# A change to a kernel

A Trainium2 kernel in Tile for eight cores. Each change is traced through the code before it is run; then its result is given, and at the end why.

## The inputs

From the reference program:

~~~python
D_MODEL = 1024
BATCH = 1
SEQ = 256
DEPTH = 1
HEAD_DIM = 64
A_HEADS = 8
B_HEADS = 8
N_SELF_HEADS = A_HEADS + B_HEADS
W_A = A_HEADS * HEAD_DIM
W_B = B_HEADS * HEAD_DIM
MOBA_BLOCK = 256
MOBA_TOPK = 3
MOBA_Q_CHUNK = 64
Q_BLOCK = 128
DSA_KV_RANK = 256
IDX_HEADS = 8
IDX_DIM = 32
DSA_TOPK = 256
REL_BUCKETS = 32
REL_MAX_DIST = 128
X_HEADS = 4
W_X = X_HEADS * HEAD_DIM
MEM_LEN = 256
N_GROUPS = 4
EXPERTS_PER_GROUP = 8
N_EXPERTS = N_GROUPS * EXPERTS_PER_GROUP
EXPERT_TOPK = 2
D_EXPERT = 512
MOE_BLOCK = 256
EPS = 1e-6
NEG = -1e30
OFF_AQ = 0
OFF_AK = OFF_AQ + W_A
OFF_AV = OFF_AK + W_A
OFF_BQ = OFF_AV + W_A
OFF_CKV = OFF_BQ + W_B
OFF_IQ = OFF_CKV + DSA_KV_RANK
OFF_IK = OFF_IQ + IDX_HEADS * IDX_DIM
OFF_IW = OFF_IK + IDX_DIM
OFF_GA = OFF_IW + IDX_HEADS
OFF_GB = OFF_GA + D_MODEL
IN_COLS = OFF_GB + D_MODEL
kernel_name = 'hybrid_moba_dsa_hmoe_block'
~~~

The reference program's inputs, by name, type and shape, before any split over the cores:

~~~text
x: bfloat16 [1, 256, 1024]
mem: bfloat16 [1, 256, 1024]
rel_bias: bfloat16 [32, 16]
final_norm: bfloat16 [1024]
norm_mix: bfloat16 [1, 1024]
w_in: bfloat16 [1, 1024, 4648]
ckv_norm: bfloat16 [1, 256]
w_uk: bfloat16 [1, 256, 512]
w_uv: bfloat16 [1, 256, 512]
w_oa: bfloat16 [1, 512, 1024]
w_ob: bfloat16 [1, 512, 1024]
w_out: bfloat16 [1, 1024, 1024]
norm_x: bfloat16 [1, 1024]
mem_norm: bfloat16 [1, 1024]
wq_x: bfloat16 [1, 1024, 256]
wk_x: bfloat16 [1, 1024, 256]
wv_x: bfloat16 [1, 1024, 256]
wo_x: bfloat16 [1, 256, 1024]
norm_moe: bfloat16 [1, 1024]
w_group: bfloat16 [1, 1024, 4]
b_group: bfloat16 [1, 4]
w_router: bfloat16 [1, 1024, 32]
b_router: bfloat16 [1, 32]
w1: bfloat16 [1, 32, 1024, 512]
w3: bfloat16 [1, 32, 1024, 512]
w2: bfloat16 [1, 32, 512, 1024]
~~~

## The kernel

This version passes the check below. Parts that the changes do not touch are left out, as marked.

~~~python
import math
import numpy as np
import ml_dtypes
from concourse import mybir
import concourse.bass as bass
DBG = None
EPS = 1e-6
BF = mybir.dt.bfloat16
F32 = mybir.dt.float32
OP = mybir.AluOpType
ACTF = mybir.ActivationFunctionType
AX = mybir.AxisListType.X
NEG = -1e30
def input_shard_spec():
    e = (None, ("core_a", "core_b", "hbm"), None, None)
    return {"w1": e, "w3": e, "w2": e, "mem": (None, ("core_a", "core_b", "hbm"), None)}
def _t5(dist):
    n = np.maximum(dist, 0)
    nf = np.maximum(n, 1).astype(np.float32)
    large = 16 + (np.log(nf / np.float32(16)) / math.log(8) * 16).astype(np.int32)
    return np.where(n < 16, n, np.minimum(large, 31))
def _consts():
# ... lines 23 to 32 left out
        for c in range(2):
            bm2[p, c, c * 2 + p // 64] = 0.125
    f["BM2"] = bm2.reshape(128, 8)
    f["iota32p"] = np.tile(np.arange(1, 33, dtype=np.float32), (128, 1))
    f["iota32"] = np.tile(np.arange(32, dtype=np.float32), (128, 1))
    b = {}
    b["identb"] = np.eye(128, dtype=np.float32)
    b["U"] = np.triu(np.ones((128, 128), np.float32), 1)
    es = np.zeros((128, 16), np.float32)
    es[np.arange(128), np.arange(128) % 16] = 1
    b["Es"] = es
    oh = np.zeros((33, 512), np.float32)
    d = 255 - np.arange(512)
    bk = _t5(d)
    for j in range(512):
# ... lines 48 to 51 left out
    def pack(dct, dt):
        off, o = {}, 0
        for k, v in dct.items():
            off[k] = (o, v.shape[1])
            o += v.shape[1]
        return np.concatenate(list(dct.values()), 1).astype(dt), off
    return pack(f, np.float32), pack(b, ml_dtypes.bfloat16), oh.astype(ml_dtypes.bfloat16)
def kernel(tc, ins, outs):
    nc = tc.nc
    v, s, g, t_ = nc.vector, nc.scalar, nc.gpsimd, nc.tensor
# ... lines 62 to 68 left out
    RG = [list(range(8))]
    def dbg(n, ap):
        if DBG is not None:
            DBG(n, ap)
    with tc.sbuf_pool(name="sb", bufs=1) as pool, tc.psum_pool(name="ps", bufs=8) as pp, tc.tile_pool(
        name="dr", bufs=1, space=bass.MemoryType.DRAM
    ) as dp:
        def T(shape, dt, name, tag=None, bufs=1):
            if tag is None:
                return pool.tile(shape, dt, name=name)
            return pool.tile(shape, dt, name=name, tag=tag, bufs=bufs)
        def PS(n, dt=F32):
            p = pp.tile([128, 512], F32, name=n, tag="b", bufs=8)
            return p if dt is F32 else p.bitcast(dt)
        def mm(out, lhsT, rhs, start, stop, tp=None):
            t_.matmul(out, lhsT, rhs, start=start, stop=stop, tile_position=tp, skip_group_check=True)
        r_ck = T([128, 8, 128], BF, "r_ck")
        r_k = T([128, 8, 32], F32, "r_k")
        r_gg = T([128, 8, 64], F32, "r_gg")
        r_km = T([128, 8, 64], F32, "r_km")
        r_vm = T([128, 2, 512], BF, "r_vm")
        r_M = T([128, 2, 256], BF, "r_M")
        r_O = T([128, 8, 64], BF, "r_O")
        r_H = T([128, 2, 1024], BF, "r_H")
        r_G = T([128, 2, 64], BF, "r_G")
        r_P = T([128, 2, 1024], BF, "r_P")
        r_F = T([128, 2, 1024], BF, "r_F")
        s.preload_act_table_set("natural_log_exp_and_others")
        chain = []
        def ld(dst, src, depth=2):
            ins_ = nc.sync.dma_start(out=dst, in_=src)
            if len(chain) >= depth:
                tc.add_manual_dep(
                    ins_.ins,
                    chain[-depth].ins.name,
                    mybir.DependencyInfo(mybir.DependencyClass.Sync, mybir.DependencyReason.DATA),
                    reason="pace",
                )
            chain.append(ins_)
        def wv(k, *idx):
            w = ins[k][0]
            for a in idx:
                w = w[a]
            return w.rearrange("(c p) f -> p c f", p=128)
        pid = nc.sync.partition_id()
# ... lines 114 to 123 left out
        ones = T([128, 128], F32, "ones")
# ... lines 125 to 136 left out
        g.dma_start(out=OHt[:], in_=oh_d[:])
        g.dma_start(out=gr[40:42, :], in_=ins["ckv_norm"][0].rearrange("(c p) -> c p", p=128))
        for i, k in enumerate(("norm_x", "mem_norm", "norm_moe")):
            g.dma_start(out=gr[8 + i * 8 : 16 + i * 8, :], in_=ins[k][0].rearrange("(c p) -> c p", p=128))
        g.dma_start(out=gr[32:40, :], in_=ins["final_norm"][:].rearrange("(c p) -> c p", p=128))
        win = wv("w_in")
        wi = T([128, 8, 296], BF, "wi", "wi")
        xo = T([32, 1024], BF, "xo", "r32", 2)
        CM = T([32, 256], F32, "CM")
        ld(wi[:], win[:, :, 2304:2600])
        for a in range(2):
            nc.sync.dma_start(out=xo[a * 16 : a * 16 + 16, :], in_=ins["x"][0, bass.ds(pid * 16 + a * 128, 16), :])
        x = T([128, 2, 1024], BF, "x", "x", 1)
        ld(x[:], ins["x"][0].rearrange("(a q) f -> q a f", q=128))
        wck = T([128, 8, 256], BF, "wck", "wck", 1)
        ld(wck[:], win[:, :, 2048:2304])
        for a in range(2):
            nc.sync.dma_start(out=CM[a * 16 : a * 16 + 16, :], in_=cm_d[bass.ds(pid * 16 + a * 128, 16), :])
        wh = T([128, 8, 256], BF, "wh", "wh", 1)
        for j in (3, 0, 1, 2):
            ld(wh[:, :, j * 64 : j * 64 + 64], win[:, :, bass.ds(pid * 64 + 512 * j, 64)], 3)
        wu = T([128, 2, 128], BF, "wu")
        for j, k in enumerate(("w_uk", "w_uv")):
            ld(wu[:, :, j * 64 : j * 64 + 64], wv(k)[:, :, bass.ds(pid * 64, 64)], 4)
        def cfx(k):
            o, n = cfo[k]
            return cf[:, o : o + n]
        def cbx(k):
            o, n = cbo[k]
            return cb[:, o : o + n]
        ident, identb = cfx("ident"), cbx("identb")
# ... lines 168 to 173 left out
        AP16 = dict(repeat="R (a p) f -> S (R p) a f", sizes={"a": 2, "p": 16})
        with cc_cm as cc, ms_cm:
            sem = list(cc.sems)
            def xchg(i, dst, src, sizes=None, **kw):
                inc = cc.remote_dma_broadcast_einops(dst[:], src, remote_sem=sem[i], sizes=sizes, **kw)
                cc.wait_inc(sem[i], inc, acquire=[dst[:]])
            def rsq(out, in_, scale=1.0):
                n = out.shape[0]
                s.activation(out, in_, ACTF.Ln, bias=c_eps[0:n, 0:1], scale=scale)
                s.activation(out, out, ACTF.Exp, scale=-0.5)
            def sigm(out, z):
                s.activation(z, z, ACTF.Exp, scale=-1.0)
                s.activation(z, z, ACTF.Ln, bias=c_eps[:, 1:2])
                s.activation(out, z, ACTF.Exp, scale=-1.0)
            def bc(ap, shape, d):
                return ap.unsqueeze(d).to_broadcast(shape)
            pg = PS("pg", BF)
# ... lines 191 to 210 left out
            gd = dp.tile([128, 2, 384], BF, name="gd")
# ... lines 212 to 232 left out
            pxs = []
            def x_tr(b2):
                px = PS("px", BF)
                for b in range(2):
                    for a in range(2):
                        t_.transpose(
                            px[:, b * 256 + a * 128 : b * 256 + a * 128 + 128],
                            x[:, a, (b2 * 2 + b) * 128 : (b2 * 2 + b) * 128 + 128],
                            identb,
                        )
                pxs.append(px)
            def x_hi(B):
                s.mul(xs[:, B, 0, :], pxs[B // 2][:, B % 2 * 256 : B % 2 * 256 + 256], gT0[:, B : B + 1])
            def x_lo(B):
                pv = pxs[B // 2][:, B % 2 * 256 : B % 2 * 256 + 256]
                v.scalar_tensor_tensor(xs[:, B, 1, :], pv, gT0[:, B : B + 1], xs[:, B, 0, :], OP.mult, OP.subtract)
            x_tr(0)
            x_hi(0)
            x_hi(1)
            x_lo(0)
            pq = PS("pq")
            for blk in range(2):
                for i in range(16):
                    b, hl = i // 2, i % 2
                    mm(pq[:, blk * 32 : blk * 32 + 32], wi[:, b, blk * 128 : blk * 128 + 128], xso[:, b, hl, :], i == 0, i == 15)
            pw = PS("pw")
            for i in range(16):
                b, hl = i // 2, i % 2
                for r in range(4):
                    mm(pw[r * 32 : r * 32 + 32, 0:8], xso[:, b, hl, :], wi[:, b, 288:296], i == 0, i == 15, (0, 32 * r))
            qi = T([128, 2, 32], F32, "qi")
            s.copy(qi[:], pq[:, 0:64].rearrange("p (c t) -> p c t", c=2))
            Qbd = T([128, 2, 4, 32], F32, "Qbd")
            for c in range(2):
                v.tensor_tensor(Qbd[:, c], bc(qi[:, c], [128, 4, 32], 1), bc(cfx("BM"), [128, 4, 32], 2), OP.mult)
            wcol = T([128, 2, 4], F32, "wcol")
            v.tensor_tensor(wcol[:], pw[:, 0:8].rearrange("p (c h) -> p c h", c=2), bc(cfx("BM"), [128, 2, 4], 1), OP.mult)
            wc = T([128, 2], F32, "wc")
            v.tensor_reduce(wc[:], wcol[:], AX, OP.add)
            x_tr(1)
            x_hi(2)
            x_hi(3)
            x_lo(1)
            rr = T([128, 2, 256], F32, "rr", "t2", 4)
            kv_ = r_k[:].rearrange("p r (a q) -> p a r q", a=2)
            pS = []
            for c in range(2):
                psS = PS("psS")
                mm(psS[:, 0:256], Qbd[:, c].rearrange("p h t -> p (h t)"), kv_, True, True)
                pS.append(psS)
            x_tr(2)
            v.tensor_scalar(rr[:, 0, :], pS[0][:, 0:256], 0.0, wc[:, 0:1], OP.max, OP.mult)
            x_lo(2)
            v.tensor_scalar(rr[:, 1, :], pS[1][:, 0:256], 0.0, wc[:, 1:2], OP.max, OP.mult)
            pss = PS("pss")
            for c in range(2):
                mm(pss[0:32, 0:256], cfx("E"), rr[:, c, :], c == 0, c == 1)
            x_tr(3)
            for B in range(4, 8):
                x_hi(B)
            for B in (3, 4, 5):
                x_lo(B)
            sc = T([32, 256], F32, "sc")
            v.tensor_tensor(sc[:], pss[0:32, 0:256], CM[:], OP.add)
            rstd = T([128, 2], F32, "rstd")
            s.activation(junk[:], x[:, 0, :], ACTF.Square, scale=1.0 / 32, accum_out=rstd[:, 0:1])
            pc = PS("pc")
            for c in range(2):
                for i in range(16):
                    b, hl = i // 2, i % 2
                    mm(pc[:, c * 32 : c * 32 + 32], wck[:, b, c * 128 : c * 128 + 128], xso[:, b, hl, :], i == 0, i == 15)
            pg1 = PS("pg1", BF)
            t_.transpose(pg1[:, 0:64], gr[:], identb[0:64, 0:64])
            gT = T([128, 64], F32, "gT")
            ck = T([128, 2, 32], F32, "ck")
            m8 = T([32, 8], F32, "m8")
            for r in range(8):
                v.max(m8[:], sc[:])
                v.match_replace(sc[:], m8[:], sc[:], -2e30)
                if r == 0:
                    v.tensor_copy(gT[:], pg1[:, 0:64])
                    v.tensor_tensor(ck[:], pc[:, 0:64].rearrange("p (c t) -> p c t", c=2), bc(rBo[:], [128, 2, 32], 1), OP.mult)
                if r in (1, 2):
                    x_lo(5 + r)
            ck2 = T([128, 2, 32], F32, "ck2")
            s.activation(ck2[:], ck[:], ACTF.Square)
            s.activation(junk[:], x[:, 1, :], ACTF.Square, scale=1.0 / 32, accum_out=rstd[:, 1:2])
            rsq(rstd[:], rstd[:])
            mk = T([32, 256], BF, "mk")
            v.tensor_scalar(mk[:], sc[:], -1.5e30, NEG, OP.is_ge, OP.mult)
            g.tensor_tensor(ck[:], ck[:], bc(gT[:, 40:42], [128, 2, 32], 2), OP.mult)
            wg = T([128, 2, 8, 128], BF, "wg", "wg", 1)
            for j in range(2):
                ld(wg[:, j], win[:, :, bass.ds(pid * 128 + 2600 + 1024 * j, 128)], 3)
            toe = T([128, 2, 2, 256], BF, "toe")
            gdo = gd[:]
            for j in range(2):
# ... lines 330 to 334 left out
            nc.sync.dma_start(out=rbias[:, 4:36], in_=ins["b_router"][0:1, :].to_broadcast([32, 32]))
            mo = T([32, 1024], BF, "mo", "r32", 2)
            ld(mo[:], ins["mem"][0])
            wkv = T([128, 8, 512], BF, "wkv", "wkv", 1)
            for j, k in enumerate(("wk_x", "wv_x")):
                ld(wkv[:, :, j * 256 : j * 256 + 256], wv(k))
            WOt = [T([128, 4, 1024], BF, f"WO{i}", f"WO{i}") for i in range(2)]
            for i in range(2):
                for j, k in enumerate(("w_oa", "w_ob")):
                    ld(WOt[i][64 * j : 64 * j + 64], ins[k][0].rearrange("(h d) f -> d h f", d=64)[:, i * 4 : i * 4 + 4])
            wot = [T([128, 4, 1024], BF, f"wout{i}", f"wout{i}") for i in range(2)]
            for i in range(4):
                ld(wot[i // 2][:, i % 2 * 2 : i % 2 * 2 + 2], wv("w_out")[:, i * 2 : i * 2 + 2])
            wr = T([128, 8, 36], BF, "wr")
            wq = T([128, 8, 296], BF, "wq", "wi")[:, :, 0:256]
            wox = T([128, 2, 1024], BF, "wox", "wck")
            ld(wq[:], wv("wq_x"))
            ld(wox[:], wv("wo_x"))
            ld(wr[:, :, 0:4], wv("w_group"))
            ld(wr[:, :, 4:36], wv("w_router"), 3)
            pqq = PS("pqq")
            pkk = PS("pkk")
            pva = PS("pva")
            for b in range(8):
                mm(pqq[0:64, 0:256], wh[:, b, 0:64], xs[:, b, 0, :], b == 0, b == 7, (0, 0))
                mm(pqq[64:128, 0:256], wh[:, b, 192:256], xs[:, b, 0, :], b == 0, False, (0, 64))
            pc2 = PS("pc2")
            for c in range(2):
                mm(pc2[:, 0:32], ones[:], ck2[:, c], c == 0, c == 1)
            for b in range(8):
                mm(pkk[0:64, 0:256], wh[:, b, 64:128], xs[:, b, 0, :], b == 0, b == 7, (0, 0))
                mm(pqq[64:128, 0:256], wh[:, b, 192:256], xs[:, b, 1, :], False, b == 7, (0, 64))
            prb = PS("prb")
            for a in range(2):
                mm(prb[:, a * 128 : a * 128 + 128], rstd[:, a : a + 1].to_broadcast([128, 128]), ident, True, True)
            rck = T([128, 32], F32, "rck")
            rsq(rck[:], pc2[:, 0:32], 1.0 / 256)
            rB = T([128, 256], F32, "rB")
            rB8 = T([128, 256], F32, "rB8")
            s.mul(rB8[:], prb[:, 0:256], 0.125)
            s.copy(rB[:], prb[:, 0:256])
            g.tensor_tensor(ck[:], ck[:], bc(rck[:], [128, 2, 32], 1), OP.mult)
            s_ck = T([128, 2, 2, 32], BF, "s_ck")
            g.tensor_copy(s_ck[:, :, 0, :], ck[:])
            g.tensor_tensor(s_ck[:, :, 1, :], ck[:], s_ck[:, :, 0, :], OP.subtract)
            xchg(0, r_ck, s_ck[:].rearrange("p c l t -> p (c l t)"), repeat="R p f -> S p R f")
            qf = T([128, 256], F32, "qf", "t1", 8)
            kf = T([128, 256], F32, "kf", "t1", 8)
            qa = T([64, 256], BF, "qa")
            ka = T([64, 256], BF, "ka")
# ... lines 385 to 396 left out
            for a in range(2):
                s.mul(vA[:, a, :], pva[:, a * 64 : a * 64 + 64], rstd[:, a : a + 1])
            s_gg = T([128, 8, 2, 2, 16], F32, "s_gg", "t2", 4)
            zs = []
            def gate_mm(j):
                pga = PS("pga")
                for i in range(16):
                    b, hl = i // 2, i % 2
                    mm(pga[:, 0:256], wg[:, j, b, :], xs[:, b, hl, :], i == 0, i == 15)
                z = T([128, 256], F32, f"z{j}", "t1", 8)
                s.copy(z[:], pga[:, 0:256])
                zs.append(z)
            def gate_z(j):
                z = zs[j]
                g.tensor_tensor(z[:], z[:], rB[:], OP.mult)
                g.tensor_scalar(z[:], z[:], -44.0, None, OP.max)
            def gate_act(j):
                sigm(s_gg[:, :, j].rearrange("p s a q -> p a s q"), zs[j][:].rearrange("p (a s q) -> p a s q", a=2, s=8))
            gate_mm(0)
            s_O = T([128, 8, 2, 2, 16], BF, "s_O")
            pls = {}
            for a in (1, 0):
                n = 128 * (a + 1)
                pl = pls[0, a] = PS("pl")
                mm(pl[:, 0:n], identb, toe[:, 0, a, 0:n], True, False)
                mm(pl[:, 0:n], qa[:, a * 128 : a * 128 + 128], ka[:, 0:n], False, True)
# ... lines 423 to 443 left out
            def sm_max(j, a):
                n = 128 * (a + 1)
                pl = pls[j, a]
                nm = T([128, 1], F32, f"nm{j}{a}")
                v.tensor_reduce(nm[:], pl[:, 0:n], AX, OP.max, negate=True)
                P = T([128, 256], BF if j == 0 else F32, f"P{j}{a}", "P", 2)
                sm = T([128, 1], F32, f"sm{j}{a}")
                s.activation(P[:, 0:n], pl[:, 0:n], ACTF.Exp, bias=nm[:], accum_out=sm[:])
                Ps[j, a] = (P, sm)
            def sm_norm(j, a):
                P, sm = Ps[j, a]
                n = 128 * (a + 1)
                v.reciprocal(sm[:], sm[:])
                v.tensor_scalar(P[:, 0:n], P[:, 0:n], sm[:], None, OP.mult)
            PTs = {}
            def sm_tr(j, a):
                dt = BF if j == 0 else F32
                P, _ = Ps[j, a]
                if j not in PTs:
                    PTs[j] = T([128, 2, 256], dt, f"PT{j}", "t2", 4)
                pt = PS("pt", dt)
                n = 128 * (a + 1)
                for b in range(a + 1):
                    t_.transpose(pt[:, b * 128 : b * 128 + 128], P[:, b * 128 : b * 128 + 128], identb if j == 0 else ident)
                (s.copy if j == 0 else v.tensor_copy)(
                    PTs[j][:, 0 : a + 1, a * 128 : a * 128 + 128], pt[:, 0:n].rearrange("p (b t) -> p b t", b=a + 1)
                )
            def pv_out(j):
                sl = slice(64 * j, 64 * j + 64)
                vv = vA if j == 0 else vB
                po = PS("po")
                mm(po[sl, 0:256], vv[:, 0, :], PTs[j][:, 0, :], True, False, (0, 64 * j))
                mm(po[sl, 128:256], vv[:, 1, :], PTs[j][:, 1, 128:256], False, True, (0, 64 * j))
                pov = po[sl, 0:256].rearrange("p (a s q) -> p a s q", a=2, s=8)
                hi = s_O[sl, :, 0].rearrange("p s a q -> p a s q")
                s.copy(hi, pov)
                v.tensor_tensor(s_O[sl, :, 1].rearrange("p s a q -> p a s q"), pov, hi, OP.subtract)
            sm_max(0, 1)
            sm_max(0, 0)
            sm_norm(0, 1)
            sm_norm(0, 0)
            sm_tr(0, 1)
            sm_tr(0, 0)
            pv_out(0)
            gate_z(0)
            rmo = T([32, 1], F32, "rmo")
            s.activation(junk[0:32, :], mo[:], ACTF.Square, scale=1.0 / 32, accum_out=rmo[:])
            rsq(rmo[:], rmo[:])
            pmo = PS("pmo", BF)
            for b in range(8):
                t_.transpose(pmo[:, b * 32 : b * 32 + 32], mo[:, b * 128 : b * 128 + 128], identb[0:32, 0:32])
            moT = T([128, 8, 32], F32, "moT", "t1", 8)
            mos = T([128, 8, 2, 32], BF, "mos")
            v.tensor_tensor(moT[:], pmo[:, 0:256].rearrange("p (b t) -> p b t", b=8), bc(gT[:, 16:24], [128, 8, 32], 2), OP.mult)
            v.tensor_copy(mos[:, :, 0, :], moT[:])
            v.tensor_tensor(mos[:, :, 1, :], moT[:], mos[:, :, 0, :], OP.subtract)
            for a in (1, 0):
                n = 128 * (a + 1)
                mm(pls[1, a][:, 0:n], identb, r_M[:, a, 0:n], False, True)
            sm_max(1, 1)
            sm_max(1, 0)
            sm_norm(1, 1)
            sm_norm(1, 0)
            gate_act(0)
            gate_mm(1)
            gate_z(1)
            sm_tr(1, 1)
            sm_tr(1, 0)
            gate_act(1)
            xchg(1, r_gg, s_gg[:].rearrange("p s j a q -> p s (j a q)"), rearrange="R p S f -> S p R f")
            pv_out(1)
            xchg(5, r_O, s_O[:].rearrange("p s l a q -> p s (l a q)"), rearrange="R p S f -> S p R f")
            pkm = PS("pkm")
            mm(pkm[:, 128:160], rmo[:].to_broadcast([32, 128]), ident[0:32, 0:32], True, True)
            rmB = T([128, 32], F32, "rmB")
            s.copy(rmB[:], pkm[:, 128:160])
            for c in range(4):
                for i in range(16):
# ... lines 522 to 534 left out
            def mem_v():
                pvt = PS("pvt", BF)
                for l in range(2):
                    for c in range(2):
                        t_.transpose(pvt[0:32, (l * 2 + c) * 128 : (l * 2 + c) * 128 + 128], vhl[:, l, c, :], identb)
                s_vm = T([32, 512], BF, "s_vm")
                s.copy(s_vm[:], pvt[0:32, 0:512])
                xchg(3, r_vm, s_vm[:], **AP16)
            def moe_w(k, e, tag=None):
                shape = [128, 8, 512] if k != "w2" else [128, 4, 1024]
                w = T(shape, BF, f"{k}_{e}", tag)
                n = shape[1] // 4
                for hf in range(4):
                    ld(w[:, hf * n : hf * n + n], wv(k, e)[:, hf * n : hf * n + n], 3)
                return w
            W1, W3, W2 = [None] * 4, [None] * 4, [None] * 4
            W1[0], W3[0] = moe_w("w1", 0), moe_w("w3", 0)
            W1[1], W3[1] = moe_w("w1", 1), moe_w("w3", 1)
# ... lines 553 to 559 left out
            for hf in range(2):
# ... lines 561 to 567 left out
                H = slice(hf * 4, hf * 4 + 4)
# ... lines 569 to 578 left out
            def resid(w, src, nk, prev, out, go, nm, div):
# ... lines 580 to 583 left out
                for hf in range(2):
                    H = slice(hf * 4, hf * 4 + 4)
# ... lines 586 to 616 left out
            QX = T([128, 2, 4, 32], F32, "QX")
# ... lines 618 to 626 left out
            PX = T([128, 256], BF, "PX")
# ... lines 628 to 632 left out
            PXT = T([128, 2, 128], BF, "PXT")
# ... lines 634 to 702 left out
            v.tensor_copy(s_G[:, 0:32], gt[:, 0])
            v.tensor_tensor(s_G[:, 32:64], gt[:, 0], s_G[:, 0:32], OP.subtract)
            dbg("gates", gt[:, 0])
            xchg(7, r_G, s_G[:], **AP16)
            g4 = T([128, 2, 4], F32, "g4")
            v.tensor_copy(g4[:], r_G[:, :, bass.ds(pidv * 4, 4)])
            v.tensor_tensor(g4[:], g4[:], r_G[:, :, bass.ds(pidv * 4 + 32, 4)], OP.add)
            ind = T([128, 2, 4], F32, "ind")
            v.tensor_scalar(ind[:], g4[:], 0.0, None, OP.is_gt)
            indb = T([128, 2, 4], BF, "indb")
            v.tensor_copy(indb[:], ind[:])
# ... lines 714 to 719 left out
            def moe_round(first):
# ... lines 721 to 724 left out
                XT = T([128, 8, 128], BF, "XT", "x", 1)
# ... lines 726 to 741 left out
                Gt = T([128, 256], BF, "Gt", "Gt")
                s.copy(Gt[:], pG[:, 0:256])
                p1_, p3_ = PS("pz1"), PS("pz3")
                pys = [PS("py0"), PS("py1")]
                sg = T([128, 512], F32, "sg", "sg")
                act = T([128, 512], BF, "act", "act")
                actT = T([128, 4, 128], BF, "actT", "actT")
                Y = T([128, 1024], BF, "Y", "wck", 1)
                pA = PS("pA", BF)
                for pr in range(2):
# ... lines 752 to 758 left out
                    v.tensor_tensor(act[sl, :], sg[sl, :], p3_[sl, :], OP.mult)
                    for fb in range(4):
                        t_.transpose(pA[:, fb * 128 + pr * 64 : fb * 128 + pr * 64 + 64], act[sl, fb * 128 : fb * 128 + 128], identb[sl, sl])
                    pAv = pA[:, 0:512].rearrange("p (f k) -> p f k", f=4)[:, :, sl]
                    v.tensor_copy(actT[:, :, sl], pAv)
                    for nh in range(2):
                        for fb in range(4):
                            for e in es2:
                                mm(pys[nh][e * 32 : e * 32 + 32, :], actT[:, fb, e * 32 : e * 32 + 32], W2[e][:, fb, nh * 512 : nh * 512 + 512], fb == 0, fb == 3, (0, e * 32))
                        eng = s.copy if nh else v.tensor_copy
                        eng(Y[sl, nh * 512 : nh * 512 + 512], pys[nh][sl, :])
                for a in range(2):
                    for nh in range(2):
                        po = PS("pout")
                        mm(po[:], Gt[:, a * 128 : a * 128 + 128], Y[:, nh * 512 : nh * 512 + 512], True, True)
# ... lines 774 to 795 left out
            for a in range(2):
                inc = cc.remote_dma_broadcast_einops(r_P[:, a, :], s_P[:, a, :], remote_sem=sem[8 if a == 0 else 11], rearrange="R (S p) f -> S (R p) f")
                cc.wait_inc(sem[8 if a == 0 else 11], inc, acquire=[r_P[:, a, :]])
            p3 = PS("p3")
            for a in range(2):
                for nb in range(8):
                    mm(p3[:, nb * 32 + a * 16 : nb * 32 + a * 16 + 16], r_P[:, a, nb * 128 : nb * 128 + 128], cbx("Es"), True, True)
            x3 = T([128, 8, 32], F32, "x3")
            v.tensor_tensor(x3[:], p3[:, 0:256].rearrange("p (b t) -> p b t", b=8), x2[:], OP.add)
            dbg("x3", x3[:])
            sq3 = T([128, 8, 32], F32, "sq3", "t1", 8)
            s.activation(sq3[:], x3[:], ACTF.Square, scale=1.0 / 32)
            pr3 = PS("pr3")
            sr3 = T([128, 32], F32, "sr3")
            v.tensor_reduce(sr3[:], sq3[:].rearrange("p b t -> p t b"), AX, OP.add)
            mm(pr3[:, 0:32], ones[:], sr3[:], True, True)
            rb3 = T([128, 32], F32, "rb3")
            rsq(rb3[:], pr3[:, 0:32])
            x3g = T([128, 8, 32], F32, "x3g", "t1", 8)
            g.tensor_tensor(x3g[:], x3[:], gT[:, 32:40].unsqueeze(2).to_broadcast([128, 8, 32]), OP.mult)
            ob = T([128, 8, 32], BF, "ob")
            v.tensor_tensor(ob[:], x3g[:], rb3[:].unsqueeze(1).to_broadcast([128, 8, 32]), OP.mult)
            pf = PS("pf", BF)
            for b in range(8):
                t_.transpose(pf[0:32, b * 128 : b * 128 + 128], ob[:, b, :], identb)
            s_F = T([32, 1024], BF, "s_F", "r32", 2)
            ov = outs[0][0].rearrange("(a q) f -> q a f", q=128)
            for hf in range(2):
                H = slice(hf * 512, hf * 512 + 512)
                (v.tensor_copy if hf else s.copy)(s_F[:, H], pf[0:32, H])
                inc = cc.remote_dma_broadcast_einops(r_F[:, :, H], s_F[:, H], remote_sem=sem[10 + 2 * hf], **AP16)
                cc.wait_inc(sem[10 + 2 * hf], inc, acquire=[r_F[:, :, H]])
                nc.sync.dma_start(out=ov[:, :, H], in_=r_F[:, :, H])
~~~

## The check

Each version is built for the chip and then run in the instruction-level simulator with its race detector on. The run must end, and the outputs must be finite and agree with the reference within bounds. A version can fail by a data race, a semaphore race, a deadlock, NaN or inf, wrong values, a read of memory that it has not written, or a refusal by the build. The simulator fills memory that was never written with NaN and refuses most reads of bytes that still belong to an earlier tile. Tile gives a tile its slot at its first write; tiles of one tag take their slots in the order in which the code first writes them, while other ready work may be reordered; a deadlock over slots is found when the kernel is built.

## Change 1, to the kernel above

~~~diff
--- before.py
+++ after.py
@@ -33,14 +33,16 @@
         for c in range(2):
             bm2[p, c, c * 2 + p // 64] = 0.125
     f["BM2"] = bm2.reshape(128, 8)
+    f["M32"] = (np.arange(128)[:, None] % 32 == np.arange(128)[None, :] % 32).astype(np.float32)
     f["iota32p"] = np.tile(np.arange(1, 33, dtype=np.float32), (128, 1))
     f["iota32"] = np.tile(np.arange(32, dtype=np.float32), (128, 1))
     b = {}
     b["identb"] = np.eye(128, dtype=np.float32)
     b["U"] = np.triu(np.ones((128, 128), np.float32), 1)
-    es = np.zeros((128, 16), np.float32)
-    es[np.arange(128), np.arange(128) % 16] = 1
-    b["Es"] = es
+    es = np.zeros((128, 2, 32), np.float32)
+    for a in range(2):
+        es[np.arange(128), a, a * 16 + np.arange(128) % 16] = 1
+    b["Es"] = es.reshape(128, 64)
     oh = np.zeros((33, 512), np.float32)
     d = 255 - np.arange(512)
     bk = _t5(d)
@@ -95,16 +97,21 @@
         r_F = T([128, 2, 1024], BF, "r_F")
         s.preload_act_table_set("natural_log_exp_and_others")
         chain = []
-        def ld(dst, src, depth=2):
+        def ld(dst, src, cap=768):
+            kb = dst.size() * 2 // 1024
+            out_, i = kb, len(chain) - 1
+            while i >= 0 and out_ + chain[i][1] <= cap:
+                out_ += chain[i][1]
+                i -= 1
             ins_ = nc.sync.dma_start(out=dst, in_=src)
-            if len(chain) >= depth:
+            if i >= 0:
                 tc.add_manual_dep(
                     ins_.ins,
-                    chain[-depth].ins.name,
+                    chain[i][0].ins.name,
                     mybir.DependencyInfo(mybir.DependencyClass.Sync, mybir.DependencyReason.DATA),
                     reason="pace",
                 )
-            chain.append(ins_)
+            chain.append((ins_, kb))
         def wv(k, *idx):
             w = ins[k][0]
             for a in idx:
@@ -139,6 +146,9 @@
         for i, k in enumerate(("norm_x", "mem_norm", "norm_moe")):
             g.dma_start(out=gr[8 + i * 8 : 16 + i * 8, :], in_=ins[k][0].rearrange("(c p) -> c p", p=128))
         g.dma_start(out=gr[32:40, :], in_=ins["final_norm"][:].rearrange("(c p) -> c p", p=128))
+        fnB = T([128, 256], BF, "fnB")
+        for c in range(4):
+            g.dma_start(out=fnB[c * 32 : c * 32 + 32, :], in_=ins["final_norm"][c * 256 : c * 256 + 256].unsqueeze(0).to_broadcast([32, 256]))
         win = wv("w_in")
         wi = T([128, 8, 296], BF, "wi", "wi")
         xo = T([32, 1024], BF, "xo", "r32", 2)
@@ -154,10 +164,10 @@
             nc.sync.dma_start(out=CM[a * 16 : a * 16 + 16, :], in_=cm_d[bass.ds(pid * 16 + a * 128, 16), :])
         wh = T([128, 8, 256], BF, "wh", "wh", 1)
         for j in (3, 0, 1, 2):
-            ld(wh[:, :, j * 64 : j * 64 + 64], win[:, :, bass.ds(pid * 64 + 512 * j, 64)], 3)
+            ld(wh[:, :, j * 64 : j * 64 + 64], win[:, :, bass.ds(pid * 64 + 512 * j, 64)])
         wu = T([128, 2, 128], BF, "wu")
         for j, k in enumerate(("w_uk", "w_uv")):
-            ld(wu[:, :, j * 64 : j * 64 + 64], wv(k)[:, :, bass.ds(pid * 64, 64)], 4)
+            ld(wu[:, :, j * 64 : j * 64 + 64], wv(k)[:, :, bass.ds(pid * 64, 64)])
         def cfx(k):
             o, n = cfo[k]
             return cf[:, o : o + n]
@@ -246,10 +256,14 @@
             def x_lo(B):
                 pv = pxs[B // 2][:, B % 2 * 256 : B % 2 * 256 + 256]
                 v.scalar_tensor_tensor(xs[:, B, 1, :], pv, gT0[:, B : B + 1], xs[:, B, 0, :], OP.mult, OP.subtract)
+            def x_lop(B):
+                pv = pxs[B // 2][:, B % 2 * 256 : B % 2 * 256 + 256]
+                xf = T([128, 256], F32, f"xf{B}", "t1", 8)
+                s.mul(xf[:], pv, gT0[:, B : B + 1])
+                g.tensor_tensor(xs[:, B, 1, :], xf[:], xs[:, B, 0, :], OP.subtract)
             x_tr(0)
             x_hi(0)
             x_hi(1)
-            x_lo(0)
             pq = PS("pq")
             for blk in range(2):
                 for i in range(16):
@@ -260,6 +274,12 @@
                 b, hl = i // 2, i % 2
                 for r in range(4):
                     mm(pw[r * 32 : r * 32 + 32, 0:8], xso[:, b, hl, :], wi[:, b, 288:296], i == 0, i == 15, (0, 32 * r))
+            pc = PS("pc")
+            def ckv_mm(c):
+                for i in range(16):
+                    b, hl = i // 2, i % 2
+                    mm(pc[:, c * 32 : c * 32 + 32], wck[:, b, c * 128 : c * 128 + 128], xso[:, b, hl, :], i == 0, i == 15)
+            ckv_mm(0)
             qi = T([128, 2, 32], F32, "qi")
             s.copy(qi[:], pq[:, 0:64].rearrange("p (c t) -> p c t", c=2))
             Qbd = T([128, 2, 4, 32], F32, "Qbd")
@@ -269,10 +289,6 @@
             v.tensor_tensor(wcol[:], pw[:, 0:8].rearrange("p (c h) -> p c h", c=2), bc(cfx("BM"), [128, 2, 4], 1), OP.mult)
             wc = T([128, 2], F32, "wc")
             v.tensor_reduce(wc[:], wcol[:], AX, OP.add)
-            x_tr(1)
-            x_hi(2)
-            x_hi(3)
-            x_lo(1)
             rr = T([128, 2, 256], F32, "rr", "t2", 4)
             kv_ = r_k[:].rearrange("p r (a q) -> p a r q", a=2)
             pS = []
@@ -280,50 +296,61 @@
                 psS = PS("psS")
                 mm(psS[:, 0:256], Qbd[:, c].rearrange("p h t -> p (h t)"), kv_, True, True)
                 pS.append(psS)
-            x_tr(2)
+            ckv_mm(1)
+            x_lo(0)
+            x_tr(1)
+            x_hi(2)
             v.tensor_scalar(rr[:, 0, :], pS[0][:, 0:256], 0.0, wc[:, 0:1], OP.max, OP.mult)
-            x_lo(2)
             v.tensor_scalar(rr[:, 1, :], pS[1][:, 0:256], 0.0, wc[:, 1:2], OP.max, OP.mult)
+            ck = T([128, 2, 32], F32, "ck")
+            v.tensor_tensor(ck[:], pc[:, 0:64].rearrange("p (c t) -> p c t", c=2), bc(rBo[:], [128, 2, 32], 1), OP.mult)
             pss = PS("pss")
             for c in range(2):
                 mm(pss[0:32, 0:256], cfx("E"), rr[:, c, :], c == 0, c == 1)
-            x_tr(3)
-            for B in range(4, 8):
-                x_hi(B)
-            for B in (3, 4, 5):
-                x_lo(B)
+            ck2 = T([128, 2, 32], F32, "ck2")
+            s.activation(ck2[:], ck[:], ACTF.Square)
+            x_hi(3)
+            x_lo(1)
+            pc2 = PS("pc2")
+            for c in range(2):
+                mm(pc2[:, 0:32], ones[:], ck2[:, c], c == 0, c == 1)
             sc = T([32, 256], F32, "sc")
             v.tensor_tensor(sc[:], pss[0:32, 0:256], CM[:], OP.add)
-            rstd = T([128, 2], F32, "rstd")
-            s.activation(junk[:], x[:, 0, :], ACTF.Square, scale=1.0 / 32, accum_out=rstd[:, 0:1])
-            pc = PS("pc")
-            for c in range(2):
-                for i in range(16):
-                    b, hl = i // 2, i % 2
-                    mm(pc[:, c * 32 : c * 32 + 32], wck[:, b, c * 128 : c * 128 + 128], xso[:, b, hl, :], i == 0, i == 15)
             pg1 = PS("pg1", BF)
             t_.transpose(pg1[:, 0:64], gr[:], identb[0:64, 0:64])
             gT = T([128, 64], F32, "gT")
-            ck = T([128, 2, 32], F32, "ck")
+            v.tensor_copy(gT[:], pg1[:, 0:64])
+            x_tr(2)
+            rck = T([128, 32], F32, "rck")
+            rsq(rck[:], pc2[:, 0:32], 1.0 / 256)
+            g.tensor_tensor(ck[:], ck[:], bc(gT[:, 40:42], [128, 2, 32], 2), OP.mult)
+            g.tensor_tensor(ck[:], ck[:], bc(rck[:], [128, 2, 32], 1), OP.mult)
+            s_ck = T([128, 2, 2, 32], BF, "s_ck")
+            g.tensor_copy(s_ck[:, :, 0, :], ck[:])
+            g.tensor_tensor(s_ck[:, :, 1, :], ck[:], s_ck[:, :, 0, :], OP.subtract)
+            xchg(0, r_ck, s_ck[:].rearrange("p c l t -> p (c l t)"), repeat="R p f -> S p R f")
+            for B in (4, 5):
+                x_hi(B)
+            x_tr(3)
+            for B in (6, 7):
+                x_hi(B)
+            for B in range(2, 6):
+                x_lop(B)
             m8 = T([32, 8], F32, "m8")
             for r in range(8):
                 v.max(m8[:], sc[:])
                 v.match_replace(sc[:], m8[:], sc[:], -2e30)
-                if r == 0:
-                    v.tensor_copy(gT[:], pg1[:, 0:64])
-                    v.tensor_tensor(ck[:], pc[:, 0:64].rearrange("p (c t) -> p c t", c=2), bc(rBo[:], [128, 2, 32], 1), OP.mult)
-                if r in (1, 2):
-                    x_lo(5 + r)
-            ck2 = T([128, 2, 32], F32, "ck2")
-            s.activation(ck2[:], ck[:], ACTF.Square)
-            s.activation(junk[:], x[:, 1, :], ACTF.Square, scale=1.0 / 32, accum_out=rstd[:, 1:2])
-            rsq(rstd[:], rstd[:])
             mk = T([32, 256], BF, "mk")
             v.tensor_scalar(mk[:], sc[:], -1.5e30, NEG, OP.is_ge, OP.mult)
-            g.tensor_tensor(ck[:], ck[:], bc(gT[:, 40:42], [128, 2, 32], 2), OP.mult)
+            for B in (6, 7):
+                x_lo(B)
+            rstd = T([128, 2], F32, "rstd")
+            for a in range(2):
+                s.activation(junk[:], x[:, a, :], ACTF.Square, scale=1.0 / 32, accum_out=rstd[:, a : a + 1])
+            rsq(rstd[:], rstd[:])
             wg = T([128, 2, 8, 128], BF, "wg", "wg", 1)
             for j in range(2):
-                ld(wg[:, j], win[:, :, bass.ds(pid * 128 + 2600 + 1024 * j, 128)], 3)
+                ld(wg[:, j], win[:, :, bass.ds(pid * 128 + 2600 + 1024 * j, 128)])
             toe = T([128, 2, 2, 256], BF, "toe")
             gdo = gd[:]
             for j in range(2):
@@ -337,47 +364,41 @@
             ld(mo[:], ins["mem"][0])
             wkv = T([128, 8, 512], BF, "wkv", "wkv", 1)
             for j, k in enumerate(("wk_x", "wv_x")):
-                ld(wkv[:, :, j * 256 : j * 256 + 256], wv(k))
+                for b in range(2):
+                    ld(wkv[:, b * 4 : b * 4 + 4, j * 256 : j * 256 + 256], wv(k)[:, b * 4 : b * 4 + 4])
             WOt = [T([128, 4, 1024], BF, f"WO{i}", f"WO{i}") for i in range(2)]
             for i in range(2):
                 for j, k in enumerate(("w_oa", "w_ob")):
-                    ld(WOt[i][64 * j : 64 * j + 64], ins[k][0].rearrange("(h d) f -> d h f", d=64)[:, i * 4 : i * 4 + 4])
+                    for h in (0, 2):
+                        ld(WOt[i][64 * j : 64 * j + 64, h : h + 2], ins[k][0].rearrange("(h d) f -> d h f", d=64)[:, i * 4 + h : i * 4 + h + 2])
             wot = [T([128, 4, 1024], BF, f"wout{i}", f"wout{i}") for i in range(2)]
-            for i in range(4):
-                ld(wot[i // 2][:, i % 2 * 2 : i % 2 * 2 + 2], wv("w_out")[:, i * 2 : i * 2 + 2])
+            for i in range(8):
+                ld(wot[i // 4][:, i % 4], wv("w_out")[:, i])
             wr = T([128, 8, 36], BF, "wr")
             wq = T([128, 8, 296], BF, "wq", "wi")[:, :, 0:256]
             wox = T([128, 2, 1024], BF, "wox", "wck")
-            ld(wq[:], wv("wq_x"))
-            ld(wox[:], wv("wo_x"))
+            for i in range(2):
+                ld(wq[:, i * 4 : i * 4 + 4], wv("wq_x")[:, i * 4 : i * 4 + 4])
+            for i in range(2):
+                ld(wox[:, i], wv("wo_x")[:, i])
             ld(wr[:, :, 0:4], wv("w_group"))
-            ld(wr[:, :, 4:36], wv("w_router"), 3)
+            ld(wr[:, :, 4:36], wv("w_router"))
             pqq = PS("pqq")
             pkk = PS("pkk")
             pva = PS("pva")
             for b in range(8):
                 mm(pqq[0:64, 0:256], wh[:, b, 0:64], xs[:, b, 0, :], b == 0, b == 7, (0, 0))
                 mm(pqq[64:128, 0:256], wh[:, b, 192:256], xs[:, b, 0, :], b == 0, False, (0, 64))
-            pc2 = PS("pc2")
-            for c in range(2):
-                mm(pc2[:, 0:32], ones[:], ck2[:, c], c == 0, c == 1)
             for b in range(8):
                 mm(pkk[0:64, 0:256], wh[:, b, 64:128], xs[:, b, 0, :], b == 0, b == 7, (0, 0))
                 mm(pqq[64:128, 0:256], wh[:, b, 192:256], xs[:, b, 1, :], False, b == 7, (0, 64))
             prb = PS("prb")
             for a in range(2):
                 mm(prb[:, a * 128 : a * 128 + 128], rstd[:, a : a + 1].to_broadcast([128, 128]), ident, True, True)
-            rck = T([128, 32], F32, "rck")
-            rsq(rck[:], pc2[:, 0:32], 1.0 / 256)
             rB = T([128, 256], F32, "rB")
             rB8 = T([128, 256], F32, "rB8")
             s.mul(rB8[:], prb[:, 0:256], 0.125)
             s.copy(rB[:], prb[:, 0:256])
-            g.tensor_tensor(ck[:], ck[:], bc(rck[:], [128, 2, 32], 1), OP.mult)
-            s_ck = T([128, 2, 2, 32], BF, "s_ck")
-            g.tensor_copy(s_ck[:, :, 0, :], ck[:])
-            g.tensor_tensor(s_ck[:, :, 1, :], ck[:], s_ck[:, :, 0, :], OP.subtract)
-            xchg(0, r_ck, s_ck[:].rearrange("p c l t -> p (c l t)"), repeat="R p f -> S p R f")
             qf = T([128, 256], F32, "qf", "t1", 8)
             kf = T([128, 256], F32, "kf", "t1", 8)
             qa = T([64, 256], BF, "qa")
@@ -398,13 +419,16 @@
                 s.mul(vA[:, a, :], pva[:, a * 64 : a * 64 + 64], rstd[:, a : a + 1])
             s_gg = T([128, 8, 2, 2, 16], F32, "s_gg", "t2", 4)
             zs = []
-            def gate_mm(j):
-                pga = PS("pga")
-                for i in range(16):
+            pgas = {}
+            def gate_mm(j, lo=0, hi=16):
+                if lo == 0:
+                    pgas[j] = PS("pga")
+                for i in range(lo, hi):
                     b, hl = i // 2, i % 2
-                    mm(pga[:, 0:256], wg[:, j, b, :], xs[:, b, hl, :], i == 0, i == 15)
+                    mm(pgas[j][:, 0:256], wg[:, j, b, :], xs[:, b, hl, :], i == 0, i == 15)
+            def gate_cp(j):
                 z = T([128, 256], F32, f"z{j}", "t1", 8)
-                s.copy(z[:], pga[:, 0:256])
+                s.copy(z[:], pgas[j][:, 0:256])
                 zs.append(z)
             def gate_z(j):
                 z = zs[j]
@@ -413,6 +437,7 @@
             def gate_act(j):
                 sigm(s_gg[:, :, j].rearrange("p s a q -> p a s q"), zs[j][:].rearrange("p (a s q) -> p a s q", a=2, s=8))
             gate_mm(0)
+            gate_cp(0)
             s_O = T([128, 8, 2, 2, 16], BF, "s_O")
             pls = {}
             for a in (1, 0):
@@ -480,12 +505,30 @@
                 v.tensor_tensor(s_O[sl, :, 1].rearrange("p s a q -> p a s q"), pov, hi, OP.subtract)
             sm_max(0, 1)
             sm_max(0, 0)
+            gate_z(0)
+            for a in (1, 0):
+                n = 128 * (a + 1)
+                mm(pls[1, a][:, 0:n], identb, r_M[:, a, 0:n], False, True)
             sm_norm(0, 1)
             sm_norm(0, 0)
+            sm_max(1, 1)
+            sm_max(1, 0)
             sm_tr(0, 1)
             sm_tr(0, 0)
+            gate_mm(1, 0, 8)
+            sm_norm(1, 1)
+            sm_norm(1, 0)
             pv_out(0)
-            gate_z(0)
+            sm_tr(1, 1)
+            sm_tr(1, 0)
+            pv_out(1)
+            xchg(5, r_O, s_O[:].rearrange("p s l a q -> p s (l a q)"), rearrange="R p S f -> S p R f")
+            gate_mm(1, 8, 16)
+            gate_cp(1)
+            gate_act(0)
+            gate_z(1)
+            gate_act(1)
+            xchg(1, r_gg, s_gg[:].rearrange("p s j a q -> p s (j a q)"), rearrange="R p S f -> S p R f")
             rmo = T([32, 1], F32, "rmo")
             s.activation(junk[0:32, :], mo[:], ACTF.Square, scale=1.0 / 32, accum_out=rmo[:])
             rsq(rmo[:], rmo[:])
@@ -497,22 +540,6 @@
             v.tensor_tensor(moT[:], pmo[:, 0:256].rearrange("p (b t) -> p b t", b=8), bc(gT[:, 16:24], [128, 8, 32], 2), OP.mult)
             v.tensor_copy(mos[:, :, 0, :], moT[:])
             v.tensor_tensor(mos[:, :, 1, :], moT[:], mos[:, :, 0, :], OP.subtract)
-            for a in (1, 0):
-                n = 128 * (a + 1)
-                mm(pls[1, a][:, 0:n], identb, r_M[:, a, 0:n], False, True)
-            sm_max(1, 1)
-            sm_max(1, 0)
-            sm_norm(1, 1)
-            sm_norm(1, 0)
-            gate_act(0)
-            gate_mm(1)
-            gate_z(1)
-            sm_tr(1, 1)
-            sm_tr(1, 0)
-            gate_act(1)
-            xchg(1, r_gg, s_gg[:].rearrange("p s j a q -> p s (j a q)"), rearrange="R p S f -> S p R f")
-            pv_out(1)
-            xchg(5, r_O, s_O[:].rearrange("p s l a q -> p s (l a q)"), rearrange="R p S f -> S p R f")
             pkm = PS("pkm")
             mm(pkm[:, 128:160], rmo[:].to_broadcast([32, 128]), ident[0:32, 0:32], True, True)
             rmB = T([128, 32], F32, "rmB")
@@ -545,7 +572,7 @@
                 w = T(shape, BF, f"{k}_{e}", tag)
                 n = shape[1] // 4
                 for hf in range(4):
-                    ld(w[:, hf * n : hf * n + n], wv(k, e)[:, hf * n : hf * n + n], 3)
+                    ld(w[:, hf * n : hf * n + n], wv(k, e)[:, hf * n : hf * n + n])
                 return w
             W1, W3, W2 = [None] * 4, [None] * 4, [None] * 4
             W1[0], W3[0] = moe_w("w1", 0), moe_w("w3", 0)
@@ -704,6 +731,12 @@
             v.tensor_tensor(s_G[:, 32:64], gt[:, 0], s_G[:, 0:32], OP.subtract)
             dbg("gates", gt[:, 0])
             xchg(7, r_G, s_G[:], **AP16)
+            px2 = PS("px2")
+            for b in range(8):
+                c = b // 2
+                mm(px2[c * 32 : c * 32 + 32, b % 2 * 128 : b % 2 * 128 + 128], x2[:, b, :], ident, True, True, (0, c * 32))
+            x2q = T([128, 256], F32, "x2q")
+            s.copy(x2q[:], px2[:, 0:256])
             g4 = T([128, 2, 4], F32, "g4")
             v.tensor_copy(g4[:], r_G[:, :, bass.ds(pidv * 4, 4)])
             v.tensor_tensor(g4[:], g4[:], r_G[:, :, bass.ds(pidv * 4 + 32, 4)], OP.add)
@@ -743,7 +776,7 @@
                 s.copy(Gt[:], pG[:, 0:256])
                 p1_, p3_ = PS("pz1"), PS("pz3")
                 pys = [PS("py0"), PS("py1")]
-                sg = T([128, 512], F32, "sg", "sg")
+                sg = T([128, 512], F32, "sg", "t2", 4)
                 act = T([128, 512], BF, "act", "act")
                 actT = T([128, 4, 128], BF, "actT", "actT")
                 Y = T([128, 1024], BF, "Y", "wck", 1)
@@ -761,10 +794,11 @@
                         t_.transpose(pA[:, fb * 128 + pr * 64 : fb * 128 + pr * 64 + 64], act[sl, fb * 128 : fb * 128 + 128], identb[sl, sl])
                     pAv = pA[:, 0:512].rearrange("p (f k) -> p f k", f=4)[:, :, sl]
                     v.tensor_copy(actT[:, :, sl], pAv)
-                    for nh in range(2):
-                        for fb in range(4):
+                    for fb in range(4):
+                        for nh in range(2):
                             for e in es2:
                                 mm(pys[nh][e * 32 : e * 32 + 32, :], actT[:, fb, e * 32 : e * 32 + 32], W2[e][:, fb, nh * 512 : nh * 512 + 512], fb == 0, fb == 3, (0, e * 32))
+                    for nh in range(2):
                         eng = s.copy if nh else v.tensor_copy
                         eng(Y[sl, nh * 512 : nh * 512 + 512], pys[nh][sl, :])
                 for a in range(2):
@@ -798,31 +832,26 @@
                 cc.wait_inc(sem[8 if a == 0 else 11], inc, acquire=[r_P[:, a, :]])
             p3 = PS("p3")
             for a in range(2):
-                for nb in range(8):
-                    mm(p3[:, nb * 32 + a * 16 : nb * 32 + a * 16 + 16], r_P[:, a, nb * 128 : nb * 128 + 128], cbx("Es"), True, True)
-            x3 = T([128, 8, 32], F32, "x3")
-            v.tensor_tensor(x3[:], p3[:, 0:256].rearrange("p (b t) -> p b t", b=8), x2[:], OP.add)
-            dbg("x3", x3[:])
-            sq3 = T([128, 8, 32], F32, "sq3", "t1", 8)
-            s.activation(sq3[:], x3[:], ACTF.Square, scale=1.0 / 32)
+                for c in range(4):
+                    mm(p3[c * 32 : c * 32 + 32, 0:256], cbx("Es")[:, a * 32 : a * 32 + 32], r_P[:, a, c * 256 : c * 256 + 256], a == 0, a == 1, (0, c * 32))
+            x3 = T([128, 256], F32, "x3")
+            v.tensor_tensor(x3[:], p3[:, 0:256], x2q[:], OP.add)
+            sq3 = T([128, 256], F32, "sq3", "t1", 8)
+            ss3 = T([128, 1], F32, "ss3")
+            s.activation(sq3[:], x3[:], ACTF.Square, scale=1.0 / 32, accum_out=ss3[:])
             pr3 = PS("pr3")
-            sr3 = T([128, 32], F32, "sr3")
-            v.tensor_reduce(sr3[:], sq3[:].rearrange("p b t -> p t b"), AX, OP.add)
-            mm(pr3[:, 0:32], ones[:], sr3[:], True, True)
-            rb3 = T([128, 32], F32, "rb3")
-            rsq(rb3[:], pr3[:, 0:32])
-            x3g = T([128, 8, 32], F32, "x3g", "t1", 8)
-            g.tensor_tensor(x3g[:], x3[:], gT[:, 32:40].unsqueeze(2).to_broadcast([128, 8, 32]), OP.mult)
-            ob = T([128, 8, 32], BF, "ob")
-            v.tensor_tensor(ob[:], x3g[:], rb3[:].unsqueeze(1).to_broadcast([128, 8, 32]), OP.mult)
-            pf = PS("pf", BF)
-            for b in range(8):
-                t_.transpose(pf[0:32, b * 128 : b * 128 + 128], ob[:, b, :], identb)
-            s_F = T([32, 1024], BF, "s_F", "r32", 2)
+            mm(pr3[:, 0:1], cfx("M32"), ss3[:], True, True)
+            rs3 = T([128, 1], F32, "rs3")
+            rsq(rs3[:], pr3[:, 0:1])
+            s_F = T([128, 256], BF, "s_F")
+            v.scalar_tensor_tensor(s_F[:], x3[:], rs3[:], fnB[:], OP.mult, OP.mult)
             ov = outs[0][0].rearrange("(a q) f -> q a f", q=128)
             for hf in range(2):
+                inc = 0
+                for c in (hf * 2, hf * 2 + 1):
+                    inc += cc.remote_dma_broadcast_einops(
+                        r_F[:, :, c * 256 : c * 256 + 256], s_F[c * 32 : c * 32 + 32, :], remote_sem=sem[10 + 2 * hf], **AP16
+                    )
                 H = slice(hf * 512, hf * 512 + 512)
-                (v.tensor_copy if hf else s.copy)(s_F[:, H], pf[0:32, H])
-                inc = cc.remote_dma_broadcast_einops(r_F[:, :, H], s_F[:, H], remote_sem=sem[10 + 2 * hf], **AP16)
                 cc.wait_inc(sem[10 + 2 * hf], inc, acquire=[r_F[:, :, H]])
                 nc.sync.dma_start(out=ov[:, :, H], in_=r_F[:, :, H])
~~~

### Trace

1. Hunks in order.
 - `_consts`: adds `M32` (128 fp32 columns). `Es` grows from 16 to 64 columns.
 - `ld`: pacing by KiB (`cap=768`) instead of by depth. `chain` now holds pairs.
 - `fnB` [128,256] BF, four Pool DMAs. Depth arguments dropped on `wh`, `wu`.
 - `x_lop`: a scalar multiply into `xf{B}` (tag "t1"), then a Pool subtract.
 - `pc`, `ck`, `ck2`, `pc2`, `rck`, `s_ck` and `xchg(0)` move up. `x_tr`, `x_hi`, `x_lo` are respread.
 - `wkv`, `WOt`, `wot`, `wq`, `wox` loads are split.
 - `gate_mm` splits into ranges, with `gate_cp` separate. The softmax of j=1, `xchg(5)` and `xchg(1)` move ahead of the memory section.
 - `px2`/`x2q` added after `xchg(7)`. `sg` moves to tag "t2". The W2 loops are swapped.
 - The tail is rebuilt with tokens on partitions: `x3`, `ss3`, `rs3`, `s_F` [128,256], two broadcasts per semaphore.

2. `ld` pacing. Sizes are `dst.size() * 2 // 1024`: `wi` 128*8*296*2 is 592; `x` is 512, so 592+512 exceeds 768 and `x` depends on `wi`. `wck` is 512: 512+512 exceeds 768, so it depends on `x`. `wh` pieces are 128 each: j=3 gives 128+512=640, then plus `x` exceeds, so the target is `x`. The last MoE piece is 256: two predecessors give 768, and the third back is the target. Every target has a smaller index, so the edges alone form no cycle. Could a load waiting for a slot close one? `wq` waits for the readers of `wi` and `wox` for those of `wck`. The printed readers are the `pq`, `pw` and `ckv_mm` matmuls, which need only loads issued earlier. Closed.

3. Split loads cover the same bytes. `WOt[i]` takes h=0 and 2, with source heads `i*4+h` to `+2`, so i=1, h=2 ends at 8. `wot[i // 4][:, i % 4]` with i=7 gives tile 1, chunk 3. `wkv` takes b=0,1 for each j, `wq` chunks 0:4 and 4:8, `wox` both rows. Nothing is left unwritten.

4. All eight `xs[:, B, 1, :]` must be written before use. `x_lo(0)`, `x_lo(1)`, `x_lop` for 2 to 5 and `x_lo(6)`, `x_lo(7)` give eight. Each is preceded by its `x_hi`: 0,1; 2; 3; 4,5; 6,7. Pool operands in `x_lop` are `xf` and `xs`, both SBUF, so the Trainium skill's ban on Pool in PSUM is met; the PSUM read is done by `s.mul`. `xf2`..`xf5` take four of eight "t1" slots and die at the Pool subtract.

5. PSUM banks at the front. First writes run `px`0, `pq`, `pw`, `pc`, `psS`0, `psS`1, `px`1, `pss`, `pc2`, `pg1`, `px`2, `px`3. At `px`1 there are at most seven of these. `pss` is the eighth, and by then `pq` is released by `qi` and `pw` by `wcol`, neither of which waits on a later bank. `pc` ends at `ck`, `psS` at `rr`, `px`0 at `x_lo(1)`. `px`1 to `px`3 last until `x_lop` and `x_lo(7)`; all needed inputs are earlier. Closed for the printed tiles; lines 191 to 232 are left out.

6. Is `pc` damaged by splitting its groups? `ckv_mm(0)` completes columns 0:32 with 16 matmuls; `ckv_mm(1)` starts on 32:64 and clears the bank's bits, not its data. The first group adds nothing afterwards. Sound.

7. The `ck` chain: `ck` is written from `pc`, squared into `ck2`, then overwritten by Pool with `gT[:, 40:42]` and `rck`. The square reads the unnormed value before the overwrite in trace order, so the dependency is kept. `gT` is copied from `pg1` just before. `pc2` uses `ones`, whose fill is among the left-out lines 125 to 136. `rBo` has no printed write after line 232, so its writer precedes its new use.

8. Slots of tag "P" (two). `sm_max(0,1)` and `sm_max(0,0)` take both; `sm_max(1,1)` now writes P11 before the code reaches `sm_tr(0,1)`, whose transposes are the last readers of P01. Does a cycle follow? P11's Exp waits for the P01 transpose. That waits for `sm_norm(0,1)`, which waits for the Exp of P01 and precedes `sm_max(1,1)`. The transpose's bank `pt` follows no bank that needs P11: `pls[0,*]` are released by their Exps. The transposes are ready work and can be scheduled while P11 waits. P10 has the same form with P00. No cycle.

9. Banks there: `pls[1,1]`, `pls[1,0]`, two `pt`, `pga`, `po` are six; `gate_cp(0)` ends the first `pga`. `pga` of j=1 accumulates over i=0..7, then 8..15 with `start` false; its bank stays live, so no other `start` clears it. `zs` gets z0 then z1 in order.

10. Printed tiles of tag "t2": `rr`, `PT0`, `PT1`, then `s_gg` at `gate_act(0)`. `sg` is 512*4 = 2048 bytes, the same as `rr`. Both `sl` halves of `sg` are written in `moe_round`, whose writing lines are left out.

11. Exchange order: `xchg(5)` now precedes `xchg(1)` on every core alike, with separate semaphores and fresh destinations. `s_O` is fully written by both `pv_out` calls before its send. No core waits for a send behind its own wait.

12. W2 swap: `pys[0]` and `pys[1]` are separate banks and each expert a separate quadrant. One group is open per bank and quadrant; `fb == 0` starts and `fb == 3` ends. Correct.

13. Tail mapping. `px2` row c*32+t, column b%2*128+i is x2 at feature b*128+i = c*256+b%2*128+i. The second `start` in a quadrant (b=1 after b=0) leaves finished data. `p3` gets row c*32+a*16+p from `Es[:, a*32:...]` with partitions R*16+p of `r_P`; a=0 starts, a=1 adds zeros or its own rows. All 128 rows by 256 columns are written, and `x3` matches in shape.

14. Norm: `ss3` sums 256 squares scaled by 1/1024; `M32` joins the four partitions with equal index mod 32, giving the mean over 1024. `fnB` row c*32.. holds `final_norm[c*256 : c*256+256]`, matching the feature layout. `rs3` is a [128,1] fp32 scalar, and all of the final operands are in SBUF.

15. Do two broadcasts on one semaphore permit an early pass? hf=0 sums `inc` over c=0,1 and waits once for the total, so every contribution is needed. Only columns `H` are then read. Each 32-row slice maps through (a p) = 2*16, and columns c*256 cover `H`.

16. Space: additions are about 512 (`M32`), 96 (`Es`), 512 (`fnB`), 1024 (`x2q`) and 512 bytes (`s_F`). The old `sg` slot frees 2048 and `ob`, `sr3`, `rb3` go too. There is no growth.

17. No fault was found. The riskiest new access is P11's write into P01's slot, closed by `sm_norm(0,1)` preceding it and by transposes that do not depend on it. Residual doubt lies in the left-out lines that load `cf` and `cb`, which holds `Es`. The forecast is a pass.

Verdict before the run: it passes the check (chance of passing: 79 in 100).

### Result

The version passed the check.

## Why change 1 passed

A near version was refused by the build:

~~~text
ValueError: I-437: Engine Pool is invalid for TensorScalarPtr instruction. Must be DVE. A scalar_tensor_tensor runs only on the Vector engine (DVE), and the compiler refuses the program. Use nc.vector.scalar_tensor_tensor
~~~

From that version to this one:

~~~diff
--- before.py
+++ after.py
@@ -256,5 +256,10 @@
             def x_lo(B):
                 pv = pxs[B // 2][:, B % 2 * 256 : B % 2 * 256 + 256]
-                g.scalar_tensor_tensor(xs[:, B, 1, :], pv, gT0[:, B : B + 1], xs[:, B, 0, :], OP.mult, OP.subtract)
+                v.scalar_tensor_tensor(xs[:, B, 1, :], pv, gT0[:, B : B + 1], xs[:, B, 0, :], OP.mult, OP.subtract)
+            def x_lop(B):
+                pv = pxs[B // 2][:, B % 2 * 256 : B % 2 * 256 + 256]
+                xf = T([128, 256], F32, f"xf{B}", "t1", 8)
+                s.mul(xf[:], pv, gT0[:, B : B + 1])
+                g.tensor_tensor(xs[:, B, 1, :], xf[:], xs[:, B, 0, :], OP.subtract)
             x_tr(0)
             x_hi(0)
@@ -330,16 +335,18 @@
             for B in (6, 7):
                 x_hi(B)
-            for B in range(2, 8):
-                x_lo(B)
+            for B in range(2, 6):
+                x_lop(B)
             m8 = T([32, 8], F32, "m8")
             for r in range(8):
                 v.max(m8[:], sc[:])
                 v.match_replace(sc[:], m8[:], sc[:], -2e30)
+            mk = T([32, 256], BF, "mk")
+            v.tensor_scalar(mk[:], sc[:], -1.5e30, NEG, OP.is_ge, OP.mult)
+            for B in (6, 7):
+                x_lo(B)
             rstd = T([128, 2], F32, "rstd")
             for a in range(2):
                 s.activation(junk[:], x[:, a, :], ACTF.Square, scale=1.0 / 32, accum_out=rstd[:, a : a + 1])
             rsq(rstd[:], rstd[:])
-            mk = T([32, 256], BF, "mk")
-            v.tensor_scalar(mk[:], sc[:], -1.5e30, NEG, OP.is_ge, OP.mult)
             wg = T([128, 2, 8, 128], BF, "wg", "wg", 1)
             for j in range(2):
@@ -770,5 +777,5 @@
                 p1_, p3_ = PS("pz1"), PS("pz3")
                 pys = [PS("py0"), PS("py1")]
-                sg = T([128, 512], F32, "sg", "sg")
+                sg = T([128, 512], F32, "sg", "t2", 4)
                 act = T([128, 512], BF, "act", "act")
                 actT = T([128, 4, 128], BF, "actT", "actT")
@@ -841,9 +848,10 @@
             ov = outs[0][0].rearrange("(a q) f -> q a f", q=128)
             for hf in range(2):
+                inc = 0
+                for c in (hf * 2, hf * 2 + 1):
+                    inc += cc.remote_dma_broadcast_einops(
+                        r_F[:, :, c * 256 : c * 256 + 256], s_F[c * 32 : c * 32 + 32, :], remote_sem=sem[10 + 2 * hf], **AP16
+                    )
                 H = slice(hf * 512, hf * 512 + 512)
-                rv = r_F[:, :, H].rearrange("p a (c f) -> p a c f", c=2)
-                inc = cc.remote_dma_broadcast_einops(
-                    rv, s_F[hf * 64 : hf * 64 + 64, :], remote_sem=sem[10 + 2 * hf], repeat="R (c a q) f -> S (R q) a c f", sizes={"c": 2, "a": 2, "q": 16}
-                )
-                cc.wait_inc(sem[10 + 2 * hf], inc, acquire=[rv])
+                cc.wait_inc(sem[10 + 2 * hf], inc, acquire=[r_F[:, :, H]])
                 nc.sync.dma_start(out=ov[:, :, H], in_=r_F[:, :, H])
~~~

The easiest place to break was the low half of `xs` for blocks 2 to 5, moved from the Vector engine to Pool. The near version issued it as `g.scalar_tensor_tensor(xs[:, B, 1, :], pv, ...)`, and the build refused: "Engine Pool is invalid for TensorScalarPtr instruction. Must be DVE". That rule comes from the message. Its `pv` is also a slice of `pxs`, a PSUM tile, which the Trainium skill's PSUM page forbids to Pool; the message does not mention this.

The passing version keeps `x_lo` on `v` and gives `x_lop` two legal steps: `s.mul(xf[:], pv, gT0[:, B : B + 1])` takes the PSUM operand on the Scalar engine into SBUF, and `g.tensor_tensor(xs[:, B, 1, :], xf[:], xs[:, B, 0, :], OP.subtract)` has only SBUF operands. `x_lop` covers 2 to 5; blocks 0, 1, 6 and 7 use `x_lo`, so all eight low halves are written.

In each half of the tail, two sends each name one 32-row slice with `AP16`; `inc +=` adds their counts, and one `cc.wait_inc` declares the total for `r_F[:, :, H]`. The near version's different send there was not reached by the printed message: not run.

On a chip. No chip run of this version is shown, and a pass in the simulator leaves that open.

The trace in hindsight. The forecast was right. Step 4 decided it, by checking Pool's operands and counting eight low halves; it named the PSUM ban, not the instruction rule that the near build reported.

Step 2's arithmetic holds. A `w1` or `w3` piece is 128*2*512*2 bytes, since `n` is 2, and a `w2` piece is 128*1*1024*2; each is 256 KiB, so a piece and two such predecessors fill 768 and the third back is the target. Its list of the readers of `wi` may be short: columns 256 to 288 have no printed reader.

Step 5's count agrees with the code: in its list `px`1 is the seventh tile and `pss` the eighth.

Steps 7, 10 and 17 rest partly on left-out lines. The result settles those doubts about `cf`, `Es`, `rBo` and `sg` for the simulator.

To carry over. When elementwise work on a PSUM tile moves to Pool, check both that Pool accepts that instruction and that every operand is in SBUF, then count that the split helpers still cover every block.
